# A change to a kernel

A Trainium2 kernel in Tile. Each change is traced through the code before it is run; then its result is given, and at the end why.

## The reference

~~~python
import math
import jax, jax.numpy as jnp
from jax import lax
import numpy as np
D_MODEL = 1024
BATCH = 1
SEQ = 256
DEPTH = 2
N_MIXERS = 2
N_SSD_LAYERS = (DEPTH + 1) // 2
N_SC_LAYERS = DEPTH // 2
RMS_EPS = 1e-5
D_FF = 2816
SSD_EXPAND = 2
SSD_D_INNER = SSD_EXPAND * D_MODEL
SSD_HEAD_DIM = 64
SSD_N_HEADS = SSD_D_INNER // SSD_HEAD_DIM
SSD_N_GROUPS = 4
SSD_HEADS_PER_GROUP = SSD_N_HEADS // SSD_N_GROUPS
SSD_D_STATE = 128
SSD_CONV_W = 4
SSD_CHUNK = 128
SSD_CONV_DIM = SSD_D_INNER + 2 * SSD_N_GROUPS * SSD_D_STATE
SSD_IN_DIM = SSD_D_INNER + SSD_CONV_DIM + SSD_N_HEADS
SSD_DT_MIN = 1e-3
SSD_DT_MAX = 1e-1
SC_CONV_W = 3
kernel_name = "hybrid_ssd_shortconv_macaron"
def rmsnorm(x, w):
    xf = x.astype(jnp.float32)
    inv = lax.rsqrt(jnp.mean(xf * xf, axis=-1, keepdims=True) + RMS_EPS)
    return (xf * inv).astype(x.dtype) * w
def swiglu(h, w_gate, w_up, w_down):
    return (jax.nn.silu(h @ w_gate) * (h @ w_up)) @ w_down
def causal_dwconv(u, w):
    k_w = w.shape[0]
    s = u.shape[1]
    upad = jnp.pad(u, ((0, 0), (k_w - 1, 0), (0, 0)))
    out = upad[:, 0:s] * w[0]
    for k in range(1, k_w):
        out = out + upad[:, k:k + s] * w[k]
    return out
def causal_decay(a_cs):
    t = a_cs.shape[-1]
    seg = a_cs[..., :, None] - a_cs[..., None, :]
    mask = jnp.tril(jnp.ones((t, t), dtype=bool))
    return jnp.exp(jnp.where(mask, seg, -jnp.inf))
def ssd_chunked(x, dt, a, bm, cm):
    b, s = x.shape[0], x.shape[1]
    nc = s // SSD_CHUNK
    G, E, P, L = SSD_N_GROUPS, SSD_HEADS_PER_GROUP, SSD_HEAD_DIM, SSD_CHUNK
    x_dt = x.astype(jnp.float32) * dt[..., None]
    xc = x_dt.reshape(b, nc, L, G, E, P)
    ac = (dt * a).reshape(b, nc, L, G, E).transpose(0, 3, 4, 1, 2)
    bc = bm.astype(jnp.float32).reshape(b, nc, L, G, SSD_D_STATE)
    cc = cm.astype(jnp.float32).reshape(b, nc, L, G, SSD_D_STATE)
    a_cs = jnp.cumsum(ac, axis=-1)
    lmat = causal_decay(a_cs)
    cb = jnp.einsum("bclgn,bcsgn->bgcls", cc, bc)
    y_diag = jnp.einsum("bgcls,bgecls,bcsgep->bclgep", cb, lmat, xc)
    decay_states = jnp.exp(a_cs[..., -1:] - a_cs)
    states = jnp.einsum("bclgn,bgecl,bclgep->bcgepn", bc, decay_states, xc)
    states = jnp.concatenate([jnp.zeros_like(states[:, :1]), states], axis=1)
    chunk_tot = jnp.pad(a_cs[..., -1], ((0, 0), (0, 0), (0, 0), (1, 0)))
    decay_chunk = causal_decay(jnp.cumsum(chunk_tot, axis=-1))
    new_states = jnp.einsum("bgezc,bcgepn->bzgepn", decay_chunk, states)
    prev_states = new_states[:, :-1]
    y_off = jnp.einsum("bclgn,bcgepn,bgecl->bclgep", cc, prev_states, jnp.exp(a_cs))
    return (y_diag + y_off).reshape(b, s, SSD_N_HEADS, P)
def ssd_mixer(h, w_in, conv_w, conv_b, dt_bias, a_log, d_skip, norm_w, w_out):
    b, s, _ = h.shape
    zxbcdt = h @ w_in
    z = zxbcdt[..., :SSD_D_INNER]
    xbc = zxbcdt[..., SSD_D_INNER:SSD_D_INNER + SSD_CONV_DIM]
    dt_raw = zxbcdt[..., SSD_D_INNER + SSD_CONV_DIM:]
    xbc = jax.nn.silu(causal_dwconv(xbc, conv_w) + conv_b)
    gn = SSD_N_GROUPS * SSD_D_STATE
    xs = xbc[..., :SSD_D_INNER].reshape(b, s, SSD_N_HEADS, SSD_HEAD_DIM)
    bm = xbc[..., SSD_D_INNER:SSD_D_INNER + gn].reshape(b, s, SSD_N_GROUPS, SSD_D_STATE)
    cm = xbc[..., SSD_D_INNER + gn:].reshape(b, s, SSD_N_GROUPS, SSD_D_STATE)
    dt = jax.nn.softplus(dt_raw.astype(jnp.float32) + dt_bias.astype(jnp.float32))
    a = -jnp.exp(a_log.astype(jnp.float32))
    y = ssd_chunked(xs, dt, a, bm, cm)
    y = y + xs.astype(jnp.float32) * d_skip.astype(jnp.float32)[:, None]
    y = y.reshape(b, s, SSD_D_INNER)
    g = y * jax.nn.silu(z.astype(jnp.float32))
    gg = g.reshape(b, s, SSD_N_GROUPS, SSD_D_INNER // SSD_N_GROUPS)
    gg = gg * lax.rsqrt(jnp.mean(gg * gg, axis=-1, keepdims=True) + RMS_EPS)
    g = gg.reshape(b, s, SSD_D_INNER).astype(h.dtype) * norm_w
    return g @ w_out
def shortconv_mixer(h, w_in, conv_w, w_out):
    bcu = h @ w_in
    bg = bcu[..., :D_MODEL]
    cg = bcu[..., D_MODEL:2 * D_MODEL]
    u = bcu[..., 2 * D_MODEL:]
    v = causal_dwconv(cg * u, conv_w)
    return (bg * v) @ w_out
def setup_inputs(seed: int = 0) -> dict:
    key = jax.random.key(seed)
    ks = jax.random.split(key, 20)
    f32 = jnp.float32
    nrm = lambda k, shape, fan_in: jax.random.normal(k, shape, f32) * (fan_in ** -0.5)
    x = jax.random.normal(ks[0], (BATCH, SEQ, D_MODEL), f32)
    norm_w = 1.0 + 0.01 * jax.random.normal(ks[1], (DEPTH, 3, D_MODEL), f32)
    ffn_w_gate = nrm(ks[2], (DEPTH, 2, D_MODEL, D_FF), D_MODEL)
    ffn_w_up = nrm(ks[3], (DEPTH, 2, D_MODEL, D_FF), D_MODEL)
    ffn_w_down = nrm(ks[4], (DEPTH, 2, D_FF, D_MODEL), D_FF)
    ssd_w_in = nrm(ks[5], (N_SSD_LAYERS, D_MODEL, SSD_IN_DIM), D_MODEL)
    ssd_conv_w = nrm(ks[6], (N_SSD_LAYERS, SSD_CONV_W, SSD_CONV_DIM), SSD_CONV_W)
    ssd_conv_b = 0.01 * jax.random.normal(ks[7], (N_SSD_LAYERS, SSD_CONV_DIM), f32)
    dt0 = jnp.exp(jax.random.uniform(ks[8], (N_SSD_LAYERS, SSD_N_HEADS), f32)
                  * (math.log(SSD_DT_MAX) - math.log(SSD_DT_MIN)) + math.log(SSD_DT_MIN))
    ssd_dt_bias = dt0 + jnp.log(-jnp.expm1(-dt0))
    ssd_a_log = jnp.log(jax.random.uniform(ks[9], (N_SSD_LAYERS, SSD_N_HEADS), f32, 1.0, 16.0))
    ssd_d = 1.0 + 0.1 * jax.random.normal(ks[10], (N_SSD_LAYERS, SSD_N_HEADS), f32)
    ssd_norm_w = 1.0 + 0.01 * jax.random.normal(ks[11], (N_SSD_LAYERS, SSD_D_INNER), f32)
    ssd_w_out = nrm(ks[12], (N_SSD_LAYERS, SSD_D_INNER, D_MODEL), SSD_D_INNER)
    sc_w_in = nrm(ks[13], (N_SC_LAYERS, D_MODEL, 3 * D_MODEL), D_MODEL)
    sc_conv_w = nrm(ks[14], (N_SC_LAYERS, SC_CONV_W, D_MODEL), SC_CONV_W)
    sc_w_out = nrm(ks[15], (N_SC_LAYERS, D_MODEL, D_MODEL), D_MODEL)
    final_norm_w = 1.0 + 0.01 * jax.random.normal(ks[16], (D_MODEL,), f32)
    return {"x": x, "norm_w": norm_w, "ffn_w_gate": ffn_w_gate, "ffn_w_up": ffn_w_up,
            "ffn_w_down": ffn_w_down, "ssd_w_in": ssd_w_in, "ssd_conv_w": ssd_conv_w,
            "ssd_conv_b": ssd_conv_b, "ssd_dt_bias": ssd_dt_bias, "ssd_a_log": ssd_a_log,
            "ssd_d": ssd_d, "ssd_norm_w": ssd_norm_w, "ssd_w_out": ssd_w_out,
            "sc_w_in": sc_w_in, "sc_conv_w": sc_conv_w, "sc_w_out": sc_w_out,
            "final_norm_w": final_norm_w}
def reference(x, norm_w, ffn_w_gate, ffn_w_up, ffn_w_down, ssd_w_in, ssd_conv_w, ssd_conv_b,
              ssd_dt_bias, ssd_a_log, ssd_d, ssd_norm_w, ssd_w_out, sc_w_in, sc_conv_w,
              sc_w_out, final_norm_w):
    for i in range(DEPTH):
        x = x + 0.5 * swiglu(rmsnorm(x, norm_w[i, 0]), ffn_w_gate[i, 0], ffn_w_up[i, 0], ffn_w_down[i, 0])
        h = rmsnorm(x, norm_w[i, 1])
        j = i // N_MIXERS
        if i % N_MIXERS == 0:
            mix = ssd_mixer(h, ssd_w_in[j], ssd_conv_w[j], ssd_conv_b[j], ssd_dt_bias[j],
                            ssd_a_log[j], ssd_d[j], ssd_norm_w[j], ssd_w_out[j])
        else:
            mix = shortconv_mixer(h, sc_w_in[j], sc_conv_w[j], sc_w_out[j])
        x = x + mix
        x = x + 0.5 * swiglu(rmsnorm(x, norm_w[i, 2]), ffn_w_gate[i, 1], ffn_w_up[i, 1], ffn_w_down[i, 1])
    return rmsnorm(x, final_norm_w)
_drawn_inputs = setup_inputs
def setup_inputs(seed=0):
    import zlib
    import numpy as np
    out = dict(_drawn_inputs(seed))
    spreads = {}
    factors = {'norm_w': 2.96,
     'ssd_conv_b': 4.222,
     'ssd_norm_w': 21.238,
     'final_norm_w': 32.724,
     'ssd_d': 8.0}
    for name, (base, spread) in spreads.items():
        noise = np.random.default_rng([zlib.crc32(name.encode()), seed]).standard_normal(out[name].shape)
        drawn = base * np.exp(spread * noise) if base else spread * noise
        out[name] = __import__('jax').numpy.asarray(drawn.astype(out[name].dtype))
    for name, factor in factors.items():
        out[name] = (out[name] * factor).astype(out[name].dtype)
    return out
~~~

## The kernel

This version passes the check below.

~~~python
from contextlib import ExitStack
import numpy as np
import concourse.bacc as bacc
import concourse.bass as bass
import concourse.tile as tile
from concourse import mybir
from concourse._compat import with_exitstack
from concourse.bass_utils import run_bass_kernel_spmd
F32 = mybir.dt.float32
F32R = mybir.dt.float32r
AF = mybir.ActivationFunctionType
ALU = mybir.AluOpType
P = 128
T = 256
D = 1024
DFF = 2816
KD = D // P
KF = DFF // P
NH = 32
DI = 2048
EPS = 1e-5
UNIT = 8 * P
C_NORM = 0
C_FINAL = C_NORM + 48
C_SSDN = C_FINAL + 8
C_CW = C_SSDN + 16
C_CB = C_CW + 96
C_SCW = C_CB + 24
C_DSK = C_SCW + 24
C_DTB = C_DSK + 16
C_ALOG = C_DTB + 32
C_ALL = C_ALOG + 32
def tile_order():
    o = []
    def col(a, c, ks, w=P):
        o.extend((a, k * P, c, w) for k in ks)
    def heads(cols, nk, last):
        for a, c in cols:
            col(a, c, range(nk - last))
        for a, c in cols:
            col(a, c, range(nk - last, nk))
    def ffn(i, j, first=False):
        g, u, d = f"gate{i}{j}", f"up{i}{j}", f"down{i}{j}"
        if first:
            for k in range(KD):
                col(g, 0, [k])
                col(u, 0, [k])
        else:
            heads([(g, 0), (u, 0)], KD, 2)
        for m in range(1, KF):
            col(g, m * P, range(KD))
            col(u, m * P, range(KD))
        heads([(d, 0), (d, P)], KF, 2)
        for m in range(2, KD):
            col(d, m * P, range(KF))
    ffn(0, 0, True)
    s = "ssd_in"
    b0, c0 = DI + DI, DI + DI + 512
    heads([(s, b0), (s, c0)], KD, 1)
    col(s, DI + 3072, range(KD), NH)
    for g in range(1, 4):
        col(s, b0 + g * P, range(KD))
        col(s, c0 + g * P, range(KD))
    for step in SSD_STEPS:
        kind, h = step[0], int(step[1])
        if kind in "xz":
            col(s, (DI if kind == "x" else 0) + (2 * h + int(step[2])) * P, range(KD))
        if kind == "o":
            for k, m in out_order(h, int(step[2])):
                col("ssd_out", m * P, [k])
    ffn(0, 1)
    ffn(1, 0)
    s = "sc_in"
    heads([(s, 0), (s, D), (s, 2 * D)], KD, 2)
    for m in range(1, KD):
        for b in range(3):
            col(s, b * D + m * P, range(KD))
    heads([("sc_out", 0), ("sc_out", P)], KD, 2)
    for m in range(2, KD):
        col("sc_out", m * P, range(KD))
    ffn(1, 1)
    return o
SSD_STEPS = (
    "d0 d1 x00 x01 z00 x10 x11 c0 z01 d2 x20 x21 t0 c1 x30 x31 z10 d3 x40 x41 t1 z11 x50 x51 c2 "
    "x60 x61 c3 x70 x71 "
    "e0 z20 u0 e1 z21 u1 y0 t2 z30 e2 z31 u2 y1 t3 z40 e3 z41 u3 n0 y2 t4 z50 r0 e4 z51 u4 y3 t5 "
    "o00 e5 o01 u5 n1 o02 y4 t6 z60 r1 e6 z61 u6 y5 o03 t7 z70 e7 z71 u7 n2 o10 y6 o11 r2 y7 o12 o13 "
    "n3 o20 o21 r3 o22 o23 o30 o31 o32 o33"
).split()
SILU_TILES = 4
RELU_HEADS = 2
def out_order(g, q):
    ks = range(4 * g, 4 * g + 4)
    if g < 3:
        return [(ks[q], m) for m in range(KD)]
    return [(k, m) for k in ks for m in (2 * q, 2 * q + 1)]
def units():
    us, cur, w, cap = [], [], 0, 2 * P
    for t in tile_order():
        if w + t[3] > cap:
            us.append(cur)
            cur, w = [], 0
            cap = 2 * P if len(us) < KD else UNIT
        cur.append(t)
        w += t[3]
    us.append(cur)
    return us
class Weights:
    LOOK = 2
    RAW = 5
    def __init__(self, nc, pool, flat, us):
        self.nc, self.pool, self.flat, self.us = nc, pool, flat, us
        self.raw, self.parts = {}, {}
        self.loaded = self.split_to = self.cur = self.idx = 0
        self.off = 0
    def load(self):
        u = self.loaded
        w = sum(t[3] for t in self.us[u])
        r = self.pool.tile([P, UNIT], F32, tag="raw", name=f"raw{u}", bufs=self.RAW)
        src = self.flat[self.off : self.off + P * w].rearrange("(p c) -> p c", p=P)
        self.nc.sync.dma_start(r[:, :w], src)
        self.off += P * w
        self.raw[u] = (r, w)
        self.loaded += 1
    def split(self):
        u = self.split_to
        while self.loaded <= min(u + self.RAW - 1, len(self.us) - 1):
            self.load()
        r, w = self.raw.pop(u)
        hi = self.pool.tile([P, UNIT], F32R, tag="whi", name=f"whi{u}", bufs=self.LOOK + 2)
        lo = self.pool.tile([P, UNIT], F32R, tag="wlo", name=f"wlo{u}", bufs=self.LOOK + 2)
        self.nc.scalar.copy(hi[:, :w], r[:, :w])
        self.nc.vector.tensor_sub(lo[:, :w], r[:, :w], hi[:, :w].bitcast(F32))
        self.parts[u] = (hi, lo)
        self.split_to += 1
    def next(self, a, r0, c0):
        if self.idx == len(self.us[self.cur]):
            self.parts.pop(self.cur)
            self.cur += 1
            self.idx = 0
        while self.split_to <= min(self.cur + self.LOOK, len(self.us) - 1):
            self.split()
        u = self.us[self.cur]
        t = u[self.idx]
        assert t[:3] == (a, r0, c0), (t, a, r0, c0)
        o = sum(x[3] for x in u[: self.idx])
        self.idx += 1
        hi, lo = self.parts[self.cur]
        return hi[:, o : o + t[3]], lo[:, o : o + t[3]]
@with_exitstack
def trunk(ctx: ExitStack, tc: tile.TileContext, xT, flat, par, cst, out):
    nc = tc.nc
    vec, act, pe = nc.vector, nc.scalar, nc.tensor
    const = ctx.enter_context(tc.tile_pool(name="const", bufs=1))
    wp = ctx.enter_context(tc.tile_pool(name="wp", bufs=2))
    big = ctx.enter_context(tc.tile_pool(name="big", bufs=1))
    tmp = ctx.enter_context(tc.tile_pool(name="tmp", bufs=2))
    psum = ctx.enter_context(tc.tile_pool(name="psum", bufs=1, space=bass.MemoryType.PSUM))
    dram = ctx.enter_context(tc.tile_pool(name="dram", bufs=1, space=bass.MemoryType.DRAM))
    W = Weights(nc, wp, flat, units())
    xa = const.tile([P, KD + KD * T], F32, tag="x", name="x")
    x = xa[:, KD:].rearrange("p (k t) -> p k t", k=KD)
    pr = const.tile([P, C_ALL], F32, tag="pr", name="pr")
    cs = const.tile([P, 3, P], F32, tag="cs", name="cs")
    meanD = const.tile([P, P], F32, tag="meanD", name="meanD")
    vec.memset(meanD, 1.0 / D)
    epst = const.tile([P, 1], F32, tag="eps", name="eps")
    vec.memset(epst, EPS)
    cuts = [0] + [KD + k * T for k in (1, 2, 4, 6, 8)]
    for a, b in zip(cuts, cuts[1:]):
        W.load()
        nc.sync.dma_start(xa[:, a:b], xT[:, a:b])
    nc.sync.dma_start(pr, par)
    nc.sync.dma_start(cs, cst)
    ident, tri, tris = cs[:, 0], cs[:, 1], cs[:, 2]
    ones = const.tile([P, 2], F32, tag="ones", name="ones")
    vec.memset(ones, 1.0)
    mhalf = const.tile([P, 2], F32, tag="mhalf", name="mhalf")
    vec.memset(mhalf, -0.5)
    def c(i):
        return pr[:, i : i + 1]
    n = [0]
    def nm(s):
        n[0] += 1
        return f"{s}_{n[0]}"
    def pair():
        return psum.tile([P, 2, 512], F32, tag="pp", name=nm("pp"), bufs=2)
    def single():
        return psum.tile([P, 512], F32, tag="ps", name=nm("ps"), bufs=4)
    def sb(tag, shape, bufs=2, dt=F32):
        return tmp.tile(shape, dt, tag=tag, name=nm(tag), bufs=bufs)
    def behind(i, first):
        if first is not None:
            tc.add_manual_dep(
                i.ins, first.ins.name,
                mybir.DependencyInfo(mybir.DependencyClass.NoSync, mybir.DependencyReason.DATA),
                reason="order",
            )
        return i
    def mm(ps, a, k, col, xs, first, last):
        hi, lo = W.next(a, k * P, col)
        if last:
            pe.matmul(ps[:, :T], lo, xs[:, 0], start=False, stop=False)
        pe.matmul(ps, hi, xs.rearrange("p a t -> p (a t)"), start=first, stop=last)
        if not last:
            pe.matmul(ps[:, :T], lo, xs[:, 0], start=False, stop=False)
    def mm3(ps, a, k, col, xs, first, last):
        hi, lo = W.next(a, k * P, col)
        pe.matmul(ps, hi, xs[:, 0], start=first, stop=False)
        pe.matmul(ps, hi, xs[:, 1], start=False, stop=False)
        trail.append(pe.matmul(ps, lo, xs[:, 0], start=False, stop=last))
    trail = []
    def run(f, tgts, nk, xs, last=0):
        cuts = ((0, nk - last), (nk - last, nk))
        if last == nk:
            cuts = [(k, k + 1) for k in range(nk)]
        for lo_k, hi_k in cuts:
            for ps, a, col in tgts:
                for k in range(lo_k, hi_k):
                    f(ps, a, k, col, xs[k], k == 0, k == nk - 1)
    def hilo(dst, src):
        act.copy(dst[:, 0], src)
        vec.tensor_sub(dst[:, 1], src, dst[:, 0].bitcast(F32))
    st = {}
    xt = []
    xw = big.tile([P, KD, T], F32, tag="xw", name="xw", bufs=1)
    def feed(m, widx, sq=True):
        xm = x[:, m]
        if widx is None:
            act.activation(xw[:, m], xm, AF.Copy, scale=c(C_FINAL + m))
        else:
            w = c(C_NORM + widx * 8 + m) if widx else xa[:, m : m + 1]
            t = big.tile([P, 2, T], F32R, tag="xhl", name=nm("xhl"), bufs=KD)
            act.activation(t[:, 0], xm, AF.Copy, scale=w)
            vec.scalar_tensor_tensor(
                t[:, 1], xm, w, t[:, 0].bitcast(F32), op0=ALU.mult, op1=ALU.subtract
            )
            st.setdefault("xhl", []).append(t)
        if sq:
            squares(m, last=widx is None and m == KD - 1)
    def squares(m, first=None, last=False):
        xm = x[:, m]
        if last:
            st["last"] = sb("sq", [P, T], 2)
            vec.tensor_mul(st["last"], xm, xm)
        elif m == 0:
            s = st["sq"] = sb("sqs", [P, T], 2)
            behind(act.activation(s, xm, AF.Square), first)
        else:
            q = sb("sq", [P, T], 2)
            behind(act.activation(q, xm, AF.Square), first)
            vec.tensor_add(st["sq"], st["sq"], q)
    def rms_inv(mean, sq):
        ps = single()
        pe.matmul(ps[:, :T], mean, sq, start=True, stop=True)
        r = sb("rt", [P, T], 1)
        act.activation(r, ps[:, :T], AF.Sqrt, bias=epst)
        v = sb("inv", [P, T], 2)
        vec.reciprocal(v, r)
        return v
    def tok_inv(scale, sq):
        ps = single()
        for b in range(2):
            pe.matmul(
                ps[:, 2 * b : 2 * b + 2], sq[:, b * P : (b + 1) * P], ones, start=True, stop=True
            )
        v = sb("tv", [P, 2], 2)
        act.activation(v, ps[:, 0:4:2], AF.Identity, bias=epst, scale=scale)
        nc.gpsimd.tensor_tensor(v, v, mhalf, op=ALU.pow)
        return v
    def spread(v):
        q = single()
        for b in range(2):
            pe.matmul(
                q[:, b * P : (b + 1) * P], v[:, b : b + 1].broadcast_to([P, P]), ident,
                start=True, stop=True,
            )
        return q[:, :T]
    def residual(m, ps, scale, widx):
        xm = x[:, m]
        t = sb("u4", [P, T], 2)
        vec.scalar_tensor_tensor(t, ps[:, T:], scale, xm, op0=ALU.mult, op1=ALU.add)
        vec.scalar_tensor_tensor(xm, ps[:, :T], scale, t, op0=ALU.mult, op1=ALU.add)
        feed(m, widx)
    def both(a):
        return a.unsqueeze(1).broadcast_to([P, 2, T])
    def split_act(t, sg, a, v):
        behind(act.copy(t[:, 0], sg), a)
        behind(vec.tensor_sub(t[:, 1], sg, t[:, 0].bitcast(F32)), v)
    def ffn(i, j, nxt):
        xs = st.pop("xhl")
        g, u, d = f"gate{i}{j}", f"up{i}{j}", f"down{i}{j}"
        acts = []
        inv = None
        done = None
        for m in range(KF):
            pp = pair()
            last = 0 if m else 2 if "sq" in st else KD
            run(mm, [(pp[:, 0], g, m * P), (pp[:, 1], u, m * P)], KD, xs, last)
            pb = sb("t2a", [P, 2, T], 2)
            s = sb("t2b", [P, 2, T], 3)
            first = act.copy(pb, pp[:, :, T:]), vec.tensor_add(s, pp[:, :, :T], pb)
            if done:
                split_act(*done, *first)
            if m == 0:
                if "sq" not in st:
                    for k in range(KD):
                        squares(k, first[0])
                inv = rms_inv(meanD, st.pop("sq"))
            vec.tensor_mul(s, s, both(inv))
            sg = sb("u3", [P, T], 2)
            silu = act.activation(sg, s[:, 0], AF.Silu)
            vec.tensor_mul(sg, sg, s[:, 1])
            t = big.tile([P, 2, T], F32R, tag="blk", name=nm("ac"), bufs=KF)
            acts.append(t)
            done = t, sg
        split_act(*done, None, None)
        if nxt is None:
            behind(act.activation(sb("rt", [P, T], 1)[:, :1], epst, AF.Sqrt), silu)
        project(d, KF, acts, 2, 0.5, nxt)
    def turn(m, first=None):
        for b in range(2):
            behind(
                pe.transpose(
                    xt[b][:, m // 4, m % 4 * P : (m % 4 + 1) * P], xw[:, m, b * P : (b + 1) * P], ident
                ),
                first,
            )
    def project(a, nk, ins, last, scale, nxt, head=2):
        if nxt is None:
            xt.extend([pair(), pair()])
        ps = [single() for _ in range(head)]
        run(mm, [(ps[m], a, m * P) for m in range(head)], nk, ins, last)
        for m in range(head):
            residual(m, ps[m], scale, nxt)
        for m in range(head, KD):
            p1 = single()
            run(mm, [(p1, a, m * P)], nk, ins)
            residual(m, p1, scale, nxt)
            if nxt is None:
                for k in [0, 1] if m == 3 else [m - 2] if m > 3 else []:
                    turn(k)
        if nxt is None:
            turn(KD - 2)
    def ssd(nxt):
        xs = st.pop("xhl")
        sq = st.pop("sq")
        ea = sb("ea", [P, NH], 1)
        tc.keep_in_program_order(act.activation(ea, pr[:, C_ALOG : C_ALOG + NH], AF.Exp))
        def conv_silu(dst, u, ct):
            a = sb("u2", [P, T], 3)
            def w(k):
                return c(C_CW + ct * 4 + k)
            act.activation(a, u, AF.Identity, bias=c(C_CB + ct), scale=w(3))
            for sh in (1, 2, 3):
                vec.scalar_tensor_tensor(
                    a[:, sh:], u[:, : T - sh], w(3 - sh), a[:, sh:], op0=ALU.mult, op1=ALU.add
                )
            silu(dst, a)
        exps, silus = [], []
        def silu(dst, src):
            silus.append(behind(act.activation(dst, src, AF.Silu), exps[0] if exps else None))
        b0, c0 = 2 * DI, 2 * DI + 512
        bT = [sb(f"bT{g}", [P, T], 1) for g in range(4)]
        cT = [sb(f"cT{g}", [P, T], 1) for g in range(4)]
        cbm = [sb(f"cbm{g}", [P, 2, P], 1) for g in range(4)]
        bk = [sb(f"bk{g}", [P, P], 1) for g in range(4)]
        raw = [None] * 4
        def bc(g):
            pp = pair()
            run(
                mm3,
                [(pp[:, 0, :T], "ssd_in", b0 + g * P), (pp[:, 1, :T], "ssd_in", c0 + g * P)],
                KD, xs, 1 if g == 0 else 0,
            )
            return pp
        def bc_norm(g, pp):
            raw[g] = sb("bc", [P, 2, T], 3)
            vec.tensor_mul(raw[g], pp[:, :, :T], both(inv))
        def bc_conv(g):
            conv_silu(bT[g], raw[g][:, 0], 16 + g)
            conv_silu(cT[g], raw[g][:, 1], 20 + g)
        def renorm(m):
            f = sb("u1", [P, T], 3)
            vec.tensor_mul(f, x[:, m], inv)
            w = c(C_NORM + 8 + m)
            t = big.tile([P, 2, T], F32R, tag="blk", name=nm("xn"), bufs=KF)
            act.activation(t[:, 0], f, AF.Copy, scale=w)
            vec.scalar_tensor_tensor(
                t[:, 1], f, w, t[:, 0].bitcast(F32), op0=ALU.mult, op1=ALU.subtract
            )
            return t
        def dt_path():
            pt = single()
            for b in range(2):
                pe.transpose(pt[:, b * NH : (b + 1) * NH], db[:NH, b * P : (b + 1) * P], ident[:NH, :NH])
            v, e, s, z, q, dt = (sb(f"dt{k}", [P, 2, NH], 1) for k in range(6))
            vec.tensor_add(
                v,
                pt[:, : 2 * NH].rearrange("p (b h) -> p b h", b=2),
                pr[:, C_DTB : C_DTB + NH].unsqueeze(1).broadcast_to([P, 2, NH]),
            )
            vec.scalar_tensor_tensor(e, v, -1.0, v, op0=ALU.mult, op1=ALU.max)
            act.activation(e, e, AF.Exp, scale=-1.0)
            vec.tensor_scalar_add(s, e, 2.0)
            vec.reciprocal(s, s)
            vec.tensor_mul(s, e, s)
            vec.tensor_mul(z, s, s)
            vec.tensor_scalar_mul(q, z, 1.0 / 15)
            for k in (13, 11, 9, 7, 5, 3):
                vec.scalar_tensor_tensor(q, q, 1.0 / k, z, op0=ALU.add, op1=ALU.mult)
            vec.scalar_tensor_tensor(q, q, 1.0, s, op0=ALU.add, op1=ALU.mult)
            vec.tensor_scalar_max(v, v, 0.0)
            vec.scalar_tensor_tensor(dt, q, 2.0, v, op0=ALU.mult, op1=ALU.add)
            ac = sb("ac", [P, 2, NH], 1)
            vec.scalar_tensor_tensor(
                ac, dt, -1.0, ea.unsqueeze(1).broadcast_to([P, 2, NH]), op0=ALU.mult, op1=ALU.mult
            )
            return dt, ac
        def decay_path(dt, ac, first):
            pa = single()
            behind(
                pe.matmul(
                    pa[:, : 2 * NH], tri, ac.rearrange("p b h -> p (b h)"), start=True, stop=True
                ),
                first,
            )
            pe.matmul(pa[:, 2 * NH : 3 * NH], tris, ac[:, 0], start=True, stop=True)
            pc = single()
            for b in range(2):
                pe.matmul(pc[:NH, b * P : (b + 1) * P], ac[:, b], tri, start=True, stop=True)
            at = sb("at", [P, T], 1)
            act.copy(at[:NH], pc[:NH, :T])
            ad = dram.tile([NH, T], F32, tag="ad", name="ad")
            nc.scalar.dma_start(ad, at[:NH])
            acs = sb("acs", [P, 2, NH], 1)
            vec.tensor_copy(acs, pa[:, : 2 * NH].rearrange("p (b h) -> p b h", b=2))
            dd = sb("dd", [P, NH], 1)
            exps.append(act.activation(dd, pa[:, 2 * NH : 3 * NH], AF.Exp))
            vec.tensor_mul(dd, dd, dt[:, 0])
            return acs, dd, ad
        def cb_path(g):
            pcb = single()
            for ch in range(2):
                sl = slice(ch * P, (ch + 1) * P)
                pe.matmul(pcb[:, sl], bT[g][:, sl], cT[g][:, sl], start=True, stop=True)
            pe.transpose(pcb[:, T : T + P], bT[g][:, :P], ident)
            vec.tensor_mul(
                cbm[g],
                pcb[:, :T].rearrange("p (b t) -> p b t", b=2),
                tri.unsqueeze(1).broadcast_to([P, 2, P]),
            )
            act.copy(bk[g], pcb[:, T : T + P])
        pp = bc(0)
        inv = sb("inv", [P, T], 2)
        act.copy(inv, spread(tok_inv(1.0 / D, sq)))
        pdt = single()
        run(mm, [(pdt[:NH], "ssd_in", DI + 3072)], KD, xs)
        db = sb("db", [P, T], 1)
        act.copy(db[:NH], pdt[:NH, T:])
        vec.tensor_add(db[:NH], pdt[:NH, :T], db[:NH])
        vec.tensor_mul(db[:NH], db[:NH], inv[:NH])
        bc_norm(0, pp)
        pp = bc(1)
        xn = [renorm(m) for m in range(4)]
        bc_norm(1, pp)
        with tc.high_priority(offset=400):
            dt, ac = dt_path()
        pp = bc(2)
        xn += [renorm(m) for m in range(4, 8)]
        bc_norm(2, pp)
        pp = bc(3)
        with tc.high_priority(offset=400):
            acs, dd, ad = decay_path(dt, ac, trail[-1])
        bc_norm(3, pp)
        xh, zh, gp = {}, {}, {}
        xdt, xdec, mt, ce, acb, state = {}, {}, {}, {}, {}, {}
        outs = [None] * 16
        def bcast(h):
            a = acb[h] = sb("acb", [P, 4, T], 2)
            nc.scalar.dma_start(a, ad[4 * h : 4 * h + 4].partition_broadcast(P))
        def do_x(h, e):
            if e == 0:
                xh[h] = big.tile([P, 2, T], F32, tag="blk", name=nm("xs"), bufs=KF)
            ps = single()
            run(mm3, [(ps[:, :T], "ssd_in", DI + (2 * h + e) * P)], KD, xn)
            conv_silu(xh[h][:, e], ps[:, :T], 2 * h + e)
        def do_z(h, e):
            if e == 0:
                zh[h] = big.tile([P, 2, T], F32, tag="blk", name=nm("zs"), bufs=KF)
            ps = single()
            run(mm3, [(ps[:, :T], "ssd_in", (2 * h + e) * P)], KD, xn)
            z = zh[h][:, e]
            if 2 * h + e < SILU_TILES:
                silu(z, ps[:, :T])
            else:
                th = sb("u3", [P, T], 2)
                act.activation(th, ps[:, :T], AF.Tanh, scale=0.5)
                vec.scalar_tensor_tensor(z, th, 1.0, ps[:, :T], op0=ALU.add, op1=ALU.mult)
        def do_t(h):
            pt = single()
            for ch in range(2):
                for e in range(2):
                    pe.transpose(
                        pt[:, ch * T + e * P : ch * T + (e + 1) * P],
                        xh[h][:, e, ch * P : (ch + 1) * P],
                        ident,
                    )
            ptv = pt.rearrange("p (c h q) -> p c h q", c=2, h=4)
            hs = slice(4 * h, 4 * h + 4)
            a = xdt[h] = sb("t2a", [P, 2, 4, 64], 2)
            vec.tensor_mul(a, ptv, dt[:, :, hs].unsqueeze(3).broadcast_to([P, 2, 4, 64]))
            b = xdec[h] = sb("xdec", [P, 4, 64], 2)
            vec.tensor_mul(b, ptv[:, 0], dd[:, hs].unsqueeze(2).broadcast_to([P, 4, 64]))
        def do_e(h):
            g = h // 2
            a = acb[h]
            e = mt[h] = sb("mt", [P, 4, T], 2)
            for q in range(4):
                for ch in range(2):
                    sl = slice(ch * P, (ch + 1) * P)
                    hd = 4 * h + q
                    if q < RELU_HEADS:
                        act.activation(
                            e[:, q, sl], a[:, q, sl], AF.Relu, bias=acs[:, ch, hd : hd + 1], scale=-1.0
                        )
                    else:
                        vec.tensor_scalar(
                            e[:, q, sl], a[:, q, sl], acs[:, ch, hd : hd + 1], 0.0,
                            op0=ALU.subtract, op1=ALU.min,
                        )
            behind(act.activation(e[:, :RELU_HEADS], e[:, :RELU_HEADS], AF.Exp, scale=-1.0), silus[-1])
            behind(act.activation(e[:, RELU_HEADS:], e[:, RELU_HEADS:], AF.Exp), silus[-1])
            vec.tensor_mul(
                e, e, cbm[g].rearrange("p b t -> p (b t)").unsqueeze(1).broadcast_to([P, 4, T])
            )
            f = ce[h] = sb("t2b", [P, 4, P], 3)
            behind(act.activation(f, a[:, :, P:], AF.Exp), silus[-1])
            vec.tensor_mul(f, f, cT[g][:, P:].unsqueeze(1).broadcast_to([P, 4, P]))
            if h + 2 < 8:
                bcast(h + 2)
        def do_u(h):
            ps = single()
            pe.matmul(
                ps[:, :T], bk[h // 2], xdec[h].rearrange("p h q -> p (h q)"), start=True, stop=True
            )
            s = state[h] = sb("state", [P, T], 2)
            act.copy(s, ps[:, :T])
        def do_y(h):
            g = h // 2
            s = state[h]
            py = single()
            for ch in range(2):
                for e in range(2):
                    for b in range(2):
                        hd = 2 * e + b
                        o = py[64 * b : 64 * b + 64, e * T + ch * P : e * T + (ch + 1) * P]
                        pe.matmul(
                            o, xdt[h][:, ch, hd], mt[h][:, hd, ch * P : (ch + 1) * P],
                            start=True, stop=ch == 0,
                        )
                        if ch == 1:
                            pe.matmul(
                                o, s[:, hd * 64 : (hd + 1) * 64], ce[h][:, hd], start=False, stop=True
                            )
            for e in range(2):
                m = 2 * h + e
                y = sb("u4", [P, T], 2)
                vec.scalar_tensor_tensor(
                    y, xh[h][:, e], c(C_DSK + m), py[:, e * T : (e + 1) * T], op0=ALU.mult, op1=ALU.add
                )
                z = zh[h][:, e]
                if m < SILU_TILES:
                    vec.tensor_mul(z, y, z)
                else:
                    vec.scalar_tensor_tensor(z, y, 0.5, z, op0=ALU.mult, op1=ALU.mult)
                if m % 4 == 0:
                    gp[g] = sb("gsq", [P, T], 2)
                    act.activation(gp[g], z, AF.Square)
                else:
                    q = sb("sq", [P, T], 2)
                    act.activation(q, z, AF.Square)
                    nc.gpsimd.tensor_add(gp[g], gp[g], q)
        def group_norm(g):
            iv = spread(tinv[g])
            for m in range(4 * g, 4 * g + 4):
                z = zh[m // 2][:, m % 2]
                f = sb("u4", [P, T], 2)
                vec.scalar_tensor_tensor(f, z, c(C_SSDN + m), iv, op0=ALU.mult, op1=ALU.mult)
                if g < 2:
                    t = big.tile([P, 2, T], F32R, tag="xhl", name=nm("gn"), bufs=KD)
                else:
                    t = big.tile([P, 2, T], F32R, tag="blk", name=nm("gn"), bufs=KF)
                outs[m] = t
                hilo(t, f)
        tinv = {}
        def do_n(g):
            tinv[g] = tok_inv(1.0 / 512, gp[g])
        acc = []
        def do_o(g, q):
            if not acc:
                acc.extend([pair(), pair()])
            for k, m in out_order(g, q):
                hi, lo = W.next("ssd_out", k * P, m * P)
                o = acc[m // 4][:, m % 4 // 2, m % 2 * T : (m % 2 + 1) * T]
                xk = outs[k]
                pe.matmul(o, hi, xk[:, 0], start=k == 0 and m % 2 == 0, stop=False)
                pe.matmul(o, hi, xk[:, 1], start=False, stop=False)
                pe.matmul(o, lo, xk[:, 0], start=False, stop=k == 15 and m % 2 == 1)
                if k == 15 and m % 2 == 1:
                    for mm_ in (m - 1, m):
                        xm = x[:, mm_]
                        o = acc[m // 4][:, m % 4 // 2, mm_ % 2 * T : (mm_ % 2 + 1) * T]
                        vec.tensor_add(xm, o, xm)
                        feed(mm_, nxt)
        bcast(0)
        bcast(1)
        todo = {
            "x": do_x, "z": do_z, "t": do_t, "e": do_e, "u": do_u, "y": do_y, "n": do_n, "r": group_norm,
            "c": cb_path, "d": bc_conv, "o": do_o,
        }
        for step in SSD_STEPS:
            todo[step[0]](*map(int, step[1:]))
    def shortconv(nxt):
        xs = st.pop("xhl")
        sq = st.pop("sq")
        outs = []
        inv = inv2 = None
        for m in range(KD):
            ps = [single() for _ in range(3)]
            run(mm3, [(ps[b][:, :T], "sc_in", b * D + m * P) for b in range(3)], KD, xs, 2 if m == 0 else 0)
            if m == 0:
                inv = rms_inv(meanD, sq)
                inv2 = sb("inv2", [P, T], 1)
                vec.tensor_mul(inv2, inv, inv)
            q = sb("u1", [P, T], 3)
            act.copy(q, ps[1][:, :T])
            vec.tensor_mul(q, ps[2][:, :T], q)
            vec.tensor_mul(q, q, inv2)
            v = sb("u2", [P, T], 3)
            def w(k):
                return c(C_SCW + m * 3 + k)
            act.activation(v, q, AF.Copy, scale=w(2))
            for sh in (1, 2):
                vec.scalar_tensor_tensor(
                    v[:, sh:], q[:, : T - sh], w(2 - sh), v[:, sh:], op0=ALU.mult, op1=ALU.add
                )
            vec.tensor_mul(v, ps[0][:, :T], v)
            vec.tensor_mul(v, v, inv)
            t = big.tile([P, 2, T], F32R, tag="blk", name=nm("sv"), bufs=KF)
            hilo(t, v)
            outs.append(t)
        project("sc_out", KD, outs, 2, 1.0, nxt)
    act.activation(sb("tv", [P, 2], 2)[:, :1], epst, AF.Silu)
    ps = single()
    for _ in range(8):
        pe.matmul(ps[:, :P], meanD, meanD, start=True, stop=True)
    for m in range(KD):
        if m < 4:
            W.split()
        feed(m, 0, sq=False)
    ffn(0, 0, 1)
    ssd(2)
    ffn(0, 1, 3)
    ffn(1, 0, 4)
    shortconv(5)
    ffn(1, 1, None)
    parts = st.pop("sq"), st.pop("last")
    inv = sb("tv", [P, 2], 2)
    ps = [single(), single()]
    for i, sq in enumerate(parts):
        for b in range(2):
            summed = pe.matmul(
                ps[b][:, :2], sq[:, b * P : (b + 1) * P], ones, start=i == 0, stop=i == 1
            )
    turn(KD - 1, summed)
    for b in range(2):
        act.activation(inv[:, b : b + 1], ps[b][:, :1], AF.Sqrt, bias=epst, scale=1.0 / D)
        vec.reciprocal(inv[:, b : b + 1], inv[:, b : b + 1])
    for c0, c1 in ((0, 512), (512, D)):
        for b in range(2):
            src = xt[b][:, c0 // 512, c0 % 512 : c0 % 512 + c1 - c0]
            dst = big.tile([P, 512], F32, tag="blk", name=nm("out"), bufs=KF)[:, : c1 - c0]
            if b == 0:
                act.activation(dst, src, AF.Copy, scale=inv[:, b : b + 1])
            else:
                vec.tensor_scalar_mul(dst, src, inv[:, b : b + 1])
            nc.sync.dma_start(out[b * P : (b + 1) * P, c0:c1], dst)
def per_channel(a):
    a = np.asarray(a, np.float32)
    t = a.shape[-1] // P
    return a.reshape(-1, t, P).transpose(2, 0, 1)
def kernel(**inputs):
    z = {k: np.asarray(v) for k, v in inputs.items()}
    src = {"ssd_in": z["ssd_w_in"][0], "ssd_out": z["ssd_w_out"][0],
           "sc_in": z["sc_w_in"][0], "sc_out": z["sc_w_out"][0]}
    for i in range(2):
        for j in range(2):
            src[f"gate{i}{j}"] = z["ffn_w_gate"][i, j]
            src[f"up{i}{j}"] = z["ffn_w_up"][i, j]
            src[f"down{i}{j}"] = z["ffn_w_down"][i, j]
    us = units()
    flat = np.empty(sum(P * t[3] for u in us for t in u), np.float32)
    o = 0
    for u in us:
        w = sum(t[3] for t in u)
        blk = flat[o : o + P * w].reshape(P, w)
        cc = 0
        for a, r0, c0, wd in u:
            blk[:, cc : cc + wd] = src[a][r0 : r0 + P, c0 : c0 + wd]
            cc += wd
        o += P * w
    xT = z["x"][0].reshape(T, KD, P).transpose(2, 1, 0).reshape(P, KD * T)
    xT = np.concatenate([per_channel(z["norm_w"][0, 0]).reshape(P, KD), xT], axis=1)
    par = np.concatenate(
        [
            per_channel(z["norm_w"]).reshape(P, 48),
            per_channel(z["final_norm_w"]).reshape(P, 8),
            per_channel(z["ssd_norm_w"]).reshape(P, 16),
            per_channel(z["ssd_conv_w"]).transpose(0, 2, 1).reshape(P, 96),
            per_channel(z["ssd_conv_b"]).reshape(P, 24),
            per_channel(z["sc_conv_w"]).transpose(0, 2, 1).reshape(P, 24),
            per_channel(np.repeat(z["ssd_d"][0], 64)).reshape(P, 16),
            np.broadcast_to(z["ssd_dt_bias"], (P, NH)),
            np.broadcast_to(z["ssd_a_log"], (P, NH)),
        ],
        axis=1,
    )
    par = np.ascontiguousarray(par)
    i = np.arange(P)
    cst = np.stack(
        [i[:, None] == i[None], i[:, None] <= i[None], i[:, None] > i[None]], axis=1
    ).astype(np.float32)
    arrays = {"xT": xT, "flat": flat, "par": par, "cst": cst}
    nc = bacc.Bacc("TRN2", target_bir_lowering=False, num_devices=1)
    args = [
        nc.dram_tensor(k, a.shape, mybir.dt.from_np(a.dtype), kind="ExternalInput").ap()
        for k, a in arrays.items()
    ]
    out = nc.dram_tensor("out", (T, D), F32, kind="ExternalOutput").ap()
    with tile.TileContext(nc) as tc:
        trunk(tc, *args, out)
    r = run_bass_kernel_spmd(nc, [arrays], core_ids=[0])
    return np.asarray(r.results[0]["out"]).reshape(1, T, D)
~~~

## The check

Each version is built for the chip and then run in the instruction-level simulator with its race detector on. The run must end, and the outputs must be finite and agree with the reference within bounds. A version can fail by a data race, a semaphore race, a deadlock, NaN or inf, wrong values, a read of memory that it has not written, or a refusal by the build. The simulator fills memory that was never written with NaN and refuses most reads of bytes that still belong to an earlier tile. Tile gives a tile its slot at its first write; tiles of one tag take their slots in the order in which the code first writes them, while other ready work may be reordered; a deadlock over slots is found when the kernel is built. The race detector takes semaphore waits and drains, with what follows from them, as order. Queue order serves between TensorE's matmuls and transposes, except in the row-tile case below; on another engine it does not order a compute instruction's write after an earlier compute instruction's read, whatever the distance. It also counts as data races, when nothing orders them, two engines on one PSUM bank and 32-partition quadrant, reads included; two matmuls from different row tiles of one tiling mode into one bank and quadrant; and two Pool instructions in which different Q7 cores both read or both write the same 16 partitions, the cores being counted from each operand's start partition. A wait on an engine's compute instruction covers its earlier compute instructions. Most reads of SBUF or PSUM bytes last written under another tensor's name are refused, padding included.

## Change 1, to the kernel above

~~~diff
--- before.py
+++ after.py
@@ -347,6 +347,7 @@
         sq = st.pop("sq")
         ea = sb("ea", [P, NH], 1)
         tc.keep_in_program_order(act.activation(ea, pr[:, C_ALOG : C_ALOG + NH], AF.Exp))
+        nc.gpsimd.tensor_scalar_mul(ea, ea, -1.0)
         def conv_silu(dst, u, ct):
             a = sb("u2", [P, T], 3)
             def w(k):
@@ -380,9 +381,9 @@
         def bc_conv(g):
             conv_silu(bT[g], raw[g][:, 0], 16 + g)
             conv_silu(cT[g], raw[g][:, 1], 20 + g)
-        def renorm(m):
+        def renorm(m, first=None):
             f = sb("u1", [P, T], 3)
-            vec.tensor_mul(f, x[:, m], inv)
+            behind(vec.tensor_mul(f, x[:, m], inv), first)
             w = c(C_NORM + 8 + m)
             t = big.tile([P, 2, T], F32R, tag="blk", name=nm("xn"), bufs=KF)
             act.activation(t[:, 0], f, AF.Copy, scale=w)
@@ -404,18 +405,19 @@
             act.activation(e, e, AF.Exp, scale=-1.0)
             vec.tensor_scalar_add(s, e, 2.0)
             vec.reciprocal(s, s)
-            vec.tensor_mul(s, e, s)
-            vec.tensor_mul(z, s, s)
-            vec.tensor_scalar_mul(q, z, 1.0 / 15)
-            for k in (13, 11, 9, 7, 5, 3):
-                vec.scalar_tensor_tensor(q, q, 1.0 / k, z, op0=ALU.add, op1=ALU.mult)
-            vec.scalar_tensor_tensor(q, q, 1.0, s, op0=ALU.add, op1=ALU.mult)
-            vec.tensor_scalar_max(v, v, 0.0)
-            vec.scalar_tensor_tensor(dt, q, 2.0, v, op0=ALU.mult, op1=ALU.add)
+            pool = nc.gpsimd
+            pool.tensor_mul(s, e, s)
+            pool.tensor_mul(z, s, s)
+            pool.tensor_scalar(q, z, 1.0 / 15, 1.0 / 13, op0=ALU.mult, op1=ALU.add)
+            for k in (11, 9, 7, 5, 3, 1):
+                pool.tensor_mul(q, q, z)
+                pool.tensor_scalar_add(q, q, 1.0 / k)
+            pool.tensor_mul(q, q, s)
+            pool.tensor_scalar_mul(q, q, 2.0)
+            pool.tensor_scalar_max(v, v, 0.0)
+            pool.tensor_add(dt, q, v)
             ac = sb("ac", [P, 2, NH], 1)
-            vec.scalar_tensor_tensor(
-                ac, dt, -1.0, ea.unsqueeze(1).broadcast_to([P, 2, NH]), op0=ALU.mult, op1=ALU.mult
-            )
+            pool.tensor_mul(ac, dt, ea.unsqueeze(1).broadcast_to([P, 2, NH]))
             return dt, ac
         def decay_path(dt, ac, first):
             pa = single()
~~~

### Trace

**1. The diff, hunk by hunk.**
- Hunk 1 adds `nc.gpsimd.tensor_scalar_mul(ea, ea, -1.0)`: SBUF tile `ea`, [128, 32], tag "ea", one slot, in place.
- Hunk 2 gives `renorm` a parameter `first=None` and wraps its `tensor_mul` in `behind`.
- Hunk 3 moves the tail of `dt_path` from VectorE to Pool. It touches `s, e, z, q, v, dt` (tags dt0 to dt5, one slot each, [128, 2, 32] F32) and `ac`. The series is rewritten, and the -1.0 factor is dropped from `ac`.
- No PSUM bank, DMA, tag or pool is added.

**2. The sign of `ea`.** The writer is `act.activation(ea, pr[...], AF.Exp)`, on ScalarE. The new Pool instruction reads and writes the same 32 columns under the same tile name. Does every reader expect the negative value? `ea` is read in one place only, the `ac` product. Before, that was (dt * -1.0) * ea; now it is dt * (-ea). Both equal -dt * exp(a_log), and the sign is exact in fp32. `decay_path` receives `ac` with the same meaning.

**3. Order around `ea`.** ScalarE writes, Pool rewrites, and Pool reads at `pool.tensor_mul(ac, dt, ea...)`. Tile records read-after-write and write-after-write by tile access and generates the semaphores. `tc.keep_in_program_order` wraps only the activation; its body is not printed. The Pool instruction depends on that activation, and the activation depends on nothing in Pool, so no cycle forms from it.

**4. `renorm`.** The calls are `renorm(m)` for m in 0..3 and then 4..7, so `first` is None each time. `behind` tests `if first is not None`, skips the edge and returns the instruction. The emitted code is the same as before, as the result was not used.

**5. The series, by hand.** The old code starts with q = z/15. The first trip, k = 13, gives (z/15 + 1/13)z; the last, k = 3, ends with a factor z; then (q + 1)s.
The new code starts with q = z/15 + 1/13.
- First trip, k = 11: q = (z/15 + 1/13)z + 1/11.
- Middle trip, k = 7: q is multiplied by z, then 1/7 is added, after 1/9 went in.
- Last trip, k = 1: q is multiplied by z, then 1.0 is added.

The bracket is therefore 1 + z/3 + z²/5 + ... + z⁷/15 in both. The old loop adds 1/13, 1/11, 1/9, 1/7, 1/5, 1/3 and then 1; the new one adds 1/13 up front and the other six in the loop. Nothing is lost or doubled.

Next come `q * s`, `q * 2.0`, `max(v, 0)` and `dt = q + v`. The old final instruction was 2q + v. With s = e/(e + 2), 2·atanh(s) = log(1 + e), so dt is still softplus. Rounding differs only by fp32 last places: multiplying by 2 is exact, and z is at most 1/9.

**6. Who writes each tile before its first read.**
- `v`: VectorE, from PSUM `pt` and `pr`.
- `e`: VectorE, then Exp on ScalarE.
- `s`: VectorE `tensor_scalar_add`, then `reciprocal`; Pool then multiplies it in place by `e`.
- `z`: first written by `pool.tensor_mul(z, s, s)`.
- `q`: first written by `pool.tensor_scalar(q, z, ...)`, which reads z rather than q.
- `dt`: first written by `pool.tensor_add(dt, q, v)`, all 64 columns.
- `ac`: first written by the last Pool instruction.

No read precedes its write.

**7. Legality on Pool.** Is any moved operand in PSUM? `pt` is read only by `vec.tensor_add(v, ...)`, which stays on VectorE. `v, e, s, z, q, dt, ac, ea` all come from `sb`, hence from pool `tmp` in SBUF. The Trainium skill's rule that GpSimd cannot touch PSUM is thus not broken. Each instruction is a tensor_tensor or a tensor_scalar with immediate constants, in fp32; the scalar-tensor-tensor form was split away. `pool.tensor_scalar` uses the argument layout that `do_e` uses on VectorE. `ea.unsqueeze(1).broadcast_to` keeps partitions in dim 0 and adds a zero step in the free dims, which is only read.

**8. Pool against Pool.** The chain has about twenty dependent instructions. Could a Q7 core read what another wrote? Every operand starts at partition 0 and spans 128, so core k reads and writes partitions 16k to 16k+15 in each. The Trainium skill's hazard on the GPSIMD page concerns partitions a different core wrote in the preceding instruction; equal start partitions exclude that here. For in-place `q`, Tile's tracked dependencies also cover each pair. The other Pool work, `pow` on `tv` and `gp[g]` sums, touches other tiles and also starts at partition 0.

**9. Pool against other engines.** `s`: VectorE `reciprocal` before the Pool multiply is read-after-write. `e`: `vec.tensor_scalar_add(s, e, 2.0)` only reads it, and so does Pool, with no later writer. `v`: `vec.scalar_tensor_tensor(e, v, -1.0, v, ...)` reads it before Pool overwrites it with the max; this is a write-after-read across engines. The chain itself does not order it: that VectorE result feeds Exp, `s`, `z`, `q`, but `max` does not consume q. The tracked WAR edge supplies the wait on VectorE. Afterwards `dt` is read by VectorE in `vec.tensor_mul(dd, dd, dt[:, 0])` and `do_t`, and `ac` by TensorE; both are plain cross-engine read-after-write. A shared SBUF port between VectorE and Pool costs time only.

**10. Deadlock.** Tags dt0 to dt5, "ac" and "ea" each hold one tile, since `ssd` is called once, so no slot is awaited. `decay_path` places its matmul behind `trail[-1]`, the last matmul of `bc(3)`. That group needs `pair()` slots freed by `bc_norm`, which depends on `inv`, not on `dt`. `inv` needs the earlier Pool `pow`; could a `dt_path` Pool instruction sit before it in the queue and wait on it? `v` derives from `db`, which derives from `inv`, so the scheduler can only place the chain after `pow`. The early `ea` scaling waits only for the Exp of `pr`.

**11. Weighing.** No fault was met. The riskiest new access is Pool's in-place `tensor_scalar_max(v, v, 0.0)` after the VectorE read of `v`; Tile's tracked write-after-read on that one tile closes it. The remaining doubt is the builder's acceptance of the Pool forms, all simple SBUF fp32 instructions. The forecast is that the version passes.

Verdict before the run: it passes the check (chance of passing: 93 in 100).

### Result

The version passed the check.

## Why change 1 passed

A near version produced NaN or inf:

~~~text
NonfiniteError: dt.float32@ps_218_2387_set+64:[[512, 128], [1, 32]]_acted has 1461 nonfinite elements, 35.6689453125%
~~~

From that version to this one:

~~~diff
--- before.py
+++ after.py
@@ -348,4 +348,5 @@
         ea = sb("ea", [P, NH], 1)
         tc.keep_in_program_order(act.activation(ea, pr[:, C_ALOG : C_ALOG + NH], AF.Exp))
+        nc.gpsimd.tensor_scalar_mul(ea, ea, -1.0)
         def conv_silu(dst, u, ct):
             a = sb("u2", [P, T], 3)
~~~

The place that could most easily break is the sign of `ac`. The change drops the -1.0 from the old `vec.scalar_tensor_tensor(ac, dt, -1.0, ea...)` and leaves `pool.tensor_mul(ac, dt, ea...)`. The line that keeps it right is `nc.gpsimd.tensor_scalar_mul(ea, ea, -1.0)`: `ea` is written by Exp, so it is positive, and apart from this in-place scaling its only reader is that product. `ac` is thus -dt * exp(a_log), as before.

The near version differs by that line alone. There `ac` is positive, so `tris` sums positive terms over later positions, and `act.activation(dd, pa[:, 2 * NH : 3 * NH], AF.Exp)` exponentiates them. The message fits: offset +64 is 2 * NH, the width is 32, and 1461 of 128 * 32 = 4096 values is 35.67 percent, where fp32 Exp overflows. The message does not name the source line, but no other activation in the printed code reads 32 columns at offset 64 of a `ps` tile.

The rule comes from the code and the reference, `a = -jnp.exp(a_log...)`: a factor taken out of one product must reappear, here in its operand. Order rests on Tile's tracked dependencies: the scaling waits for Exp and the product for the scaling. All Pool operands in the chain start at partition 0, so each Q7 core stays on its own 16 partitions.

The trace in hindsight. Step 2 decided it: it asked whether every reader of `ea` expects the negative value and found one reader, the `ac` product. Step 5's series recounts correctly: seven added constants, 1/13 to 1, and z at most 1/9. The Pool tail is 20 instructions, as "about twenty" says. Step 11 called the in-place max on `v` the riskiest access; the near run shows the sign was the sharper one, and step 2 had closed it. Step 3 noted the unprinted body of `keep_in_program_order`; step 11 left the builder's acceptance of the Pool forms open. The simulator pass settles both for the build and simulator; a chip run is not run.

To carry over. When a constant factor, here a minus sign, is moved from a product into one of its operands, check that the operand is rescaled exactly once before the product and that no other reader expects the old value, above all where the result feeds an Exp.
